# A change to a kernel

A Trainium2 kernel in raw Bass. Each change is traced through the code before it is run; then its result is given, and at the end why.

## The inputs

From the reference program:

~~~python
D_MODEL = 1024
BATCH = 1
SEQ = 2048
DEPTH = 2
DEC_BATCH = 8
DEC_SEQ = 16
PAST_LEN = 256
CHUNK = 64
N_A_LAYERS = DEPTH // 2
N_B_LAYERS = DEPTH - N_A_LAYERS
CONV_WIDTH = 3
D_CONV = D_MODEL
N_HEADS = 16
HEAD_DIM = 64
D_ATTN = N_HEADS * HEAD_DIM
Q_BLOCK = 128
EPS = 1e-6
kernel_name = "yoco_shortconv_stickbreaking_step"
_drawn_inputs = setup_inputs
def setup_inputs(seed: int = 0) -> dict:
    key = jax.random.key(seed)
    ks = jax.random.split(key, 20)
    f32 = jnp.float32
    nrm = lambda k, shape, s: jax.random.normal(k, shape, f32) * s
    return {
        "x_prompt": nrm(ks[0], (BATCH, SEQ, D_MODEL), 1.0),
        "x_sample": nrm(ks[1], (DEC_BATCH, DEC_SEQ, D_MODEL), 1.0),
        "state_conv": nrm(ks[2], (N_A_LAYERS, DEC_BATCH, CONV_WIDTH - 1, D_CONV), 1.0),
        "cache_k": nrm(ks[3], (DEC_BATCH, PAST_LEN, N_HEADS, HEAD_DIM), 1.0),
        "cache_v": nrm(ks[4], (DEC_BATCH, PAST_LEN, N_HEADS, HEAD_DIM), 1.0),
        "a_norm_pre": 1.0 + nrm(ks[5], (N_A_LAYERS, D_MODEL), 0.02),
        "a_w_in": nrm(ks[6], (N_A_LAYERS, D_MODEL, 4 * D_CONV), D_MODEL ** -0.5),
        "a_conv_w": nrm(ks[7], (N_A_LAYERS, CONV_WIDTH, D_CONV), CONV_WIDTH ** -0.5),
        "a_w_out": nrm(ks[8], (N_A_LAYERS, D_CONV, D_MODEL), D_CONV ** -0.5),
        "a_norm_post": 1.0 + nrm(ks[9], (N_A_LAYERS, D_MODEL), 0.02),
        "kv_norm": 1.0 + nrm(ks[10], (D_MODEL,), 0.02),
        "w_k": nrm(ks[11], (D_MODEL, D_ATTN), D_MODEL ** -0.5),
        "w_v": nrm(ks[12], (D_MODEL, D_ATTN), D_MODEL ** -0.5),
        "b_norm_pre": 1.0 + nrm(ks[13], (N_B_LAYERS, D_MODEL), 0.02),
        "b_w_in": nrm(ks[14], (N_B_LAYERS, D_MODEL, 2 * D_ATTN), D_MODEL ** -0.5),
        "b_w_out": nrm(ks[15], (N_B_LAYERS, D_ATTN, D_MODEL), D_ATTN ** -0.5),
        "b_norm_post": 1.0 + nrm(ks[16], (N_B_LAYERS, D_MODEL), 0.02),
    }
def setup_inputs(seed=0):
    import zlib
    import numpy as np
    out = dict(_drawn_inputs(seed))
    spreads = {}
    factors = {'a_norm_post': 3.278, 'kv_norm': 2.886, 'b_norm_pre': 4.149, 'b_norm_post': 4.945}
    for name, (base, spread) in spreads.items():
        noise = np.random.default_rng([zlib.crc32(name.encode()), seed]).standard_normal(out[name].shape)
        drawn = base * np.exp(spread * noise) if base else spread * noise
        out[name] = __import__('jax').numpy.asarray(drawn.astype(out[name].dtype))
    for name, factor in factors.items():
        out[name] = (out[name] * factor).astype(out[name].dtype)
    return out
~~~

## The kernel

This version passes the check below. Parts that the changes do not touch are left out, as marked.

~~~python
import concourse.bass as bass
from concourse import mybir
from contextlib import ExitStack
import itertools
import numpy as np
F32 = mybir.dt.float32
F32R = mybir.dt.float32r
ALU = mybir.AluOpType
ACT = mybir.ActivationFunctionType
P = 128
D = 1024
KT = D // P
SEQ = 2048
NB, NQ = 8, 16
T = SEQ + NB * NQ
NT = T // P
PAST = 256
H, HD = 16, 64
SCALE = HD ** -0.5
EPS = 1e-6
CW = 3
GROUPS = [(0, 512), (512, 512), (1024, 384), (1408, 384), (1792, 384)]
NG = len(GROUPS)
QT = SEQ // P
QG = 4
NGQ = QT // QG
MASKED = -1e30
def nothing(*_):
    pass
def token_tiles(eng, first, second, third=nothing, slots=2):
    def step(j, k):
        at = lambda k: (j + k // slots, k % slots)
# ... lines 33 to 50 left out
def apart(eng, passed):
    eng.sem_inc(passed, 1)
# ... lines 53 to 55 left out
def make_tools(nc, ctx):
    def sb(name, shape, dt=F32):
        return ctx.enter_context(nc.sbuf_tensor(name, shape, dt))
    def pb(name, shape):
        return ctx.enter_context(nc.psum_tensor(name, shape, F32))
    sems = []
    def sem(name):
        sems.append(nc.alloc_semaphore(name))
        return sems[-1]
    def give_back():
        nc.clear_and_free_semaphores(sems)
        nc.all_engine_barrier()
    ctx.callback(give_back)
# ... lines 69 to 75 stand in the diff
        x_in = sb("n_x", [P, S, D])
        xs = sb("n_xs", [P, S, D])
        junk = sb("n_junk", [P, D])
        ss = sb("n_ss", [P, S])
# ... lines 80 to 85 left out
        eps_set, ident_loaded, consts_loaded = sem("n_eps_set"), sem("n_ident_loaded"), sem("n_consts_loaded")
        raw_loaded, gain_loaded, next_loaded = sem2("n_raw_loaded"), sem("n_gain_loaded"), sem("n_next_loaded")
        hi_ready, scaled, split = sem("n_w_hi"), sem("n_w_scaled"), sem("n_w_split")
        projected, passed, warm = sem("n_projected"), sem("n_passed"), sem("n_warm")
        HK = KT // 2
        raw, _, _, (gain, _) = room
        block = ctx.enter_context(nc.Block())
        @block.sync
        def _(sp):
            def load(j, s):
                sp.wait_ge(xs_ready[s], j)
                if is_sample(j, s, S):
                    src = x_sample
                else:
                    src = x_prompt[bass.ds((S * j + s) * P, P), :]
                sp.dma_start(x_in[:, s, :], src).then_inc(x_loaded[s], 16)
            for t in range(S):
                load(0, t)
                if t == 0:
                    sp.dma_start(ident[:, :], ident_in).then_inc(ident_loaded, 16)
            for m in range(2):
                sp.dma_start(raw[:, m, :, :], order[m][0](0)).then_inc(raw_loaded[m], 16)
# ... lines 108 to 111 left out
            for dst, src in consts:
                sp.dma_start(dst, src, allow_slow_non_contiguous=True).then_inc(consts_loaded, 16)
            sp.wait_ge(consts_loaded, 16 * len(consts))
        @block.gpsimd
        def _(pool):
            load_gains(pool, [gain], [gain_in], gain_loaded)
            pool.wait_ge(gain_loaded, 16)
            for s in range(2):
# ... lines 120 to 123 left out
                pool.dma_start(raw[:, s, :, :], order[2 + s][0](0)).then_inc(next_loaded, 16)
            pool.wait_ge(next_loaded, 32)
        @block.scalar
        def _(act):
            act.wait_ge(eps_set, 1)
            act.activation(std[:, 0:1], epsb[:, :], ACT.Sqrt).then_inc(warm, 1)
            act.wait_ge(warm, 1)
            def sums(j, s):
# ... lines 132 to 136 left out
                act.activation(std[:, s:s + 1], ss[:, s:s + 1], ACT.Sqrt, scale=1.0 / D,
                               bias=epsb[:, :]).then_inc(std_ready[s], 1)
            def high(j, s):
                t = S * j + s
                for h in range(2):
                    act.wait_ge(turned[h], t + 1 + S * h)
                    act.activation(xh[:, h * HK:(h + 1) * HK, bass.ds(t * P, P)], ps[:, h, :, :],
                                   ACT.Copy).then_inc(hi_done[h], 1)
            token_tiles(act, sums, high, slots=S)
        @block.vector
        def _(dve):
            dve.memset(epsb[:, :], EPS).then_inc(eps_set, 1)
            def scale(j, s):
# ... lines 150 to 153 left out
                dve.tensor_scalar(xs[:, s, :], x_in[:, s, :], rstd[:, s:s + 1], None,
                                  ALU.mult).then_inc(xs_ready[s], 1)
            def low(j, s):
                t = S * j + s
                at = bass.ds(t * P, P)
                for h in range(2):
                    half = slice(h * HK, (h + 1) * HK)
                    dve.wait_ge(hi_done[h], t + 1)
# ... lines 162 to 170 stand in the diff
            pe.wait_ge(ident_loaded, 16)
            def project_group(g, kt0, kt1):
                a, n = GROUPS[g]
                if kt0 == 0:
# ... lines 175 to 177 left out
                mm = project(pe, pg[g][:, 0:n], room[1][0], room[2][0], xh, xl, a, n, kt0, kt1)
                if kt1 == KT:
                    mm.then_inc(projected, 1)
            for t in range(NT):
                j, s = divmod(t, S)
                pe.wait_ge(xs_ready[s], j + 1)
                for h in range(2):
                    wait_past(pe, lo_done[h], t)
                    for i in range(HK):
                        kt = h * HK + i
                        mm = pe.transpose(ps[:, h, i, :], xs[:, s, kt * P:(kt + 1) * P], ident[:, :])
                    mm.then_inc(turned[h], 1)
# ... lines 190 to 195 left out
def stream_room(nc, ctx, tag, n_gains):
    new = lambda name, shape, dt=F32: ctx.enter_context(nc.sbuf_tensor(tag + name, shape, dt))
# ... lines 198 to 205 left out
    for tile, src in zip(gains, sources):
# ... lines 207 to 255 left out
def project(pe, out, w_h, w_l, x_h, x_l, a, n, kt0=0, kt1=KT):
    for kt in range(kt0, kt1):
# ... lines 258 to 260 left out
        mm = pe.matmul(out, w_l[:, kt, :], x_h[:, kt, r], start=False, stop=(kt == KT - 1))
    return mm
def phase_conv(nc, order, room, pg, st_rows, cw_all, ident, xh, xl, y_t, y_stored, e_stored, conv_p, conv_s):
    with ExitStack() as ctx:
        sb, pb, sem, sem2 = make_tools(nc, ctx)
# ... lines 266 to 278 left out
        passed = sem("c_passed")
# ... lines 280 to 301 left out
        def _(pe):
            for c in range(KT):
                mm = pe.transpose(pm[:, 0, c * 16:(c + 1) * 16], st_rows[:, c * P:(c + 1) * P],
# ... lines 305 to 307 left out
            def projections(c, first_m):
                for m in range(first_m, 4):
                    s = m % 2
                    pe.wait_ge(w_ready[s], 2 * c + m // 2 + 1)
                    for g, (a, n) in enumerate(GROUPS):
                        pe.wait_ge(evac[(m - 1) % 4], NG * c + g + 1)
                        mm = project(pe, pg[g][:, 0:n], wh[s], wl[s], xh, xl, a, n)
# ... lines 315 to 319 left out
            for c in range(KT):
                mm = pe.transpose(pm[0:18, c // 4, (c % 4) * P:(c % 4 + 1) * P], edge[:, c, :], ident[:, :])
# ... lines 322 to 389 left out
def out_weights(nc, ctx, tag):
    wh = ctx.enter_context(nc.sbuf_tensor(tag + "wh", [P, KT, D], F32R))
    at = (nc.sbuf_base + 31) // 32 * 32
# ... lines 393 to 399 left out
X_PARTS = [(0, 2 * i, 2 * i + 2) for i in range(FIRST_PARTS)] + [(1, 0, KT // 2), (1, KT // 2, KT)]
X_PARTS += [(g, 0, KT) for g in range(2, NG)]
def split_high(act, x32, xh, x_hi, first, end):
    for g, k0, k1 in X_PARTS[first:end]:
        a, n = GROUPS[g]
        act.activation(xh[:, k0:k1, a:a + n], x32[:, k0:k1, a:a + n], ACT.Copy).then_inc(x_hi, 1)
def split_low(dve, x32, xh, xl, x_hi, x_lo, first, end):
    for i in range(first, end):
        g, k0, k1 = X_PARTS[i]
# ... lines 409 to 412 left out
def phase_out(nc, tag, y_t, y_stored, e_stored, w_out, post_gain, x_prompt, x_sample, ident, epsb, out_prompt, out_sample,
              x32, xh, xl, x_hi, x_lo, stored, begin_next):
    with ExitStack() as ctx:
        sb, pb, sem, sem2 = make_tools(nc, ctx)
# ... lines 417 to 431 left out
        consts, passed = sem(tag + "consts"), sem(tag + "passed")
# ... lines 433 to 440 left out
        def _(sp):
            def load_y(j, s):
                sp.dma_start(y_in[:, s, :, :], y_view[:, :, bass.ds((2 * j + s) * P, P)]).then_inc(y_loaded[s], 16)
            def load(j, s):
# ... lines 445 to 448 left out
                src = x_sample if is_sample(j, s) else x_prompt[bass.ds((2 * j + s) * P, P), :]
# ... lines 450 to 461 left out
        def _(pool):
            def store(j, s):
                pool.wait_ge(summed[s], j + 1)
                apart(pool, passed)
                dst = out_sample if is_sample(j, s) else out_prompt[bass.ds((2 * j + s) * P, P), :]
# ... lines 467 to 471 left out
        def _(act):
# ... lines 473 to 493 left out
            def keep(j, s):
# ... lines 495 to 579 left out
VW = 512
NVH = D // VW
# ... lines 582 to 585 left out
        sb, pb, sem, sem2 = make_tools(nc, ctx)
        sb("v_x_room", [P, KT * T])
        room = whole_room(sb, "v_", room)
        raw, wh, wl, (gain_kv, gain_b) = room
        hi = sb("v_hi", [P, 2, 512], F32R)
        lo = sb("v_lo", [P, 512], F32R)
# ... lines 592 to 594 left out
        vh = at_top("v_vh", [P, KT, VW], F32R, 0)
        vl, v_raw = (at_top("v_" + n, [P, KT, VW], dt, KT * VW * 4) for n, dt in (("vl", F32R), ("v_raw", F32)))
        pg = [pb(f"v_pg{g}", [P, 512]) for g in range(NG)]
# ... lines 598 to 600 left out
        passed, passed_sp = sem("v_passed"), sem("v_passed_sp")
# ... lines 602 to 605 left out
        v_loaded, v_hi, v_ready = sem2("v_v_loaded", KT), sem("v_v_hi"), sem("v_v_ready")
# ... lines 607 to 609 left out
        NV = NVH * NT
# ... lines 611 to 839 left out
Z_W = 512
ORDER = list(reversed(range(NGQ)))
UNITS = [(g, kp) for g in ORDER for kp in reversed(range(g + 1))]
# ... lines 843 to 846 left out
LEAD = 3800
PE_AT, ACT_AT, DVE_AT, POOL_AT, SP_AT = 0, 0, 600, 900, 1000
ZS, TS, US, KS, PS, AS, LAG = 2, 3, 4, 4, 8, 4, 2
# ... lines 850 to 854 left out
TOP_SIZE, EARLY_SIZE = 16 * SEQ, 8 * SEQ + 4 * (SEQ - FIRST_Q)
# ... lines 856 to 873 left out
PIECE_AT = run_up(piece_width(n) for n in range(N_PIECE))
# ... lines 875 to 903 left out
    for at, gx, m, part in chunks(pr):
# ... lines 905 to 916 left out
        self.top = top
        self.q, self.kh, self.kl = (at_top("a_" + n, [P, SEQ], F32R, at)
                                    for n, at in (("q0", Q_AT), ("kh0", KH_AT), ("kl0", KL_AT)))
# ... lines 920 to 924 left out
        for dst, top, bottom in self.sources:
# ... lines 926 to 937 left out
        _, top, bottom = self.sources[0]
        for part, src in ((slice(0, HD), top), (slice(HD, P), bottom)):
            sp.dma_start(self.q[part, 0:FIRST_Q].bitcast(F32), src[0:HD, 0:FIRST_Q]).then_inc(loaded, 16)
def phase_attend(nc, x_d, qz_v, w_room, qh_t, ql_t, kh_t, kl_t, sz_t, v_prompt, ident, oa_t, ob_t,
                 late, at_top, early, o_stored, ahead):
    with ExitStack() as ctx:
        sb, pb, sem, sem2 = make_tools(nc, ctx)
# ... lines 945 to 952 left out
        v_in = sb("a_v_in", [P, 2, QT, HD])
        a = sb("a_a", [P, US, QG, Z_W])
        keep = sb("a_keep", [P, KS, Z_W + 1])
        prod = sb("a_prod", [P, PS, Z_W + 2])
        ath = sb("a_ath", [P, AS, QG * P], F32R)
        atl = sb("a_atl", [P, AS, QG * P], F32R)
# ... lines 959 to 965 left out
        restart = pb("a_restart", [P, Z_W])
        assert nc.sbuf_base <= early.top - (TOP_SIZE - EARLY_SIZE)
        passed, passed_sp, q_rest = sem("a_passed"), sem("a_passed_sp"), sem("a_q_rest")
        qk_loaded, v_loaded = sem2("a_qk_loaded"), sem2("a_v_loaded")
        v_hi, v_ready = sem2("a_v_hi"), sem2("a_v_ready")
        z_ready, z_used, scanned, weighted = (sem("a_" + n) for n in ("z_ready", "z_used", "scanned", "weighted"))
        t_ready, at_hi, at_split, av_done = (sem("a_" + n) for n in ("t_ready", "at_hi", "at_split", "av_done"))
        ends_set, restart_set, o_read = sem("a_ends_set"), sem("a_restart_set"), sem("a_o_read")
# ... lines 974 to 1015 left out
        def _(sp):
# ... lines 1017 to 1021 left out
            def load_v(pr, hh):
                cols = bass.ds((2 * pr + hh) * HD, HD)
# ... lines 1024 to 1034 left out
            def do(what, pr, hh, n):
                last = is_pair(pr, NPAIR - 1)
                if what == "out":
# ... lines 1038 to 1040 left out
                    rows, at = bass.ds((2 * pr + hh) * HD, HD), slice(g * QG * P, (g + 1) * QG * P)
# ... lines 1042 to 1112 left out
        def _(pe):
# ... lines 1114 to 1131 left out
            def multiply(pr, hh, b):
                u, j = BLOCKS[b]
                c0, kb = block_from(b), QG * UNITS[u][1] + j
# ... lines 1135 to 1143 left out
            def value(pr, hh, b):
# ... lines 1145 to 1152 left out
                for q in range(block_from(b) // P, QG):
                    mm = pe.transpose(pt[:, turn_slot(hh, b), q * P:(q + 1) * P],
# ... lines 1155 to 1159 left out
            def chunk(pr, gx, m, part):
# ... lines 1161 to 1170 left out
                for k in range(PART_KT):
# ... lines 1172 to 1175 left out
                    mm = pe.matmul(pq[:, 0:n], wl[m][:, kt, :], x_h, start=False, stop=(kt == KT - 1))
# ... lines 1177 to 1191 left out
        def _(act):
            act.sem_inc(z_used, ZS)
            def score(pr, hh, n):
# ... lines 1195 to 1201 left out
                act.activation(keep[:, n % KS, 0:w], pz[:, n % ZS, 0:w], ACT.Sigmoid,
                               scale=-SCALE).then_inc(z_used, 1)
# ... lines 1204 to 1286 left out
        def _(pool):
# ... lines 1288 to 1296 left out
            def split_v(pr, hh):
                pool.wait_ge(v_loaded[hh], 16 * (pr + 1))
                apart(pool, passed)
                pool.tensor_copy(v2[hh][:, :, 0, :], v_in[:, hh, :, :]).then_inc(v_hi[hh], 1)
                pool.wait_ge(v_hi[hh], pr + 1)
                pool.tensor_tensor(v2[hh][:, :, 1, :], v_in[:, hh, :, :], v2[hh][:, :, 0, :].bitcast(F32),
                                   ALU.subtract).then_inc(v_ready[hh], 1)
# ... lines 1304 to 1335 left out
class Ahead:
# ... lines 1337 to 1350 left out
    def load_keys(self, sp, b):
        for kb in range(PAST // P):
            sp.dma_start(self.k_in[:, kb, :], self.cache_k[b, kb * P:(kb + 1) * P, :]).then_inc(self.k_loaded, 16)
    def load_sample(self, sp):
        self.load_keys(sp, 0)
        for dst, src in zip(self.new, self.new_from):
            sp.dma_start(dst[:, :, :], feature_major(src)[:, :, SEQ:T]).then_inc(self.new_loaded, 16)
    def load_y(self, sp, u, s):
        tok = bass.ds((QT - 1 - u) * P, P)
        for i, v in enumerate(self.y_from):
            sp.dma_start(self.y_in[:, s, i, :, :], feature_major(v)[:, :, tok]).then_inc(self.y_loaded[s], 16)
    def load_x(self, sp, u, s):
        sp.dma_start(self.x_io[:, s, :], self.x1[bass.ds((QT - 1 - u) * P, P), :]).then_inc(self.x_loaded[s], 16)
    def load_heads(self, sp, u, kts):
        tok = slice((QT - 1 - u) * P, (QT - u) * P)
        for i, v in enumerate(self.y_from[:2]):
            sp.dma_start(self.y_in[:, u, i, kts, :], feature_major(v)[:, kts, tok]).then_inc(self.y_loaded[u], 16)
    def load_tile(self, sp, u):
        tok = slice((QT - 1 - u) * P, (QT - u) * P)
        self.load_heads(sp, u, slice(0, KT - 1))
        sp.dma_start(self.y_in[:, u, 2, :, :], feature_major(self.y_from[2])[:, :, tok]).then_inc(self.y_loaded[u], 16)
# ... lines 1372 to 1378 stand in the diff
        NK, KB = PAST + NQ, PAST // P
        HP = KT // 2
# ... lines 1381 to 1386 stand in the diff
        y_loaded, x_loaded = ahead.y_loaded, ahead.x_loaded
        wh = sb("g_wh", [P, KT, D], F32R)
        gain = sb("g_gain", [P, D])
        yh, yl = ([at_weights(f"g_{n}{s}", [P, KT, P], F32R, (2 * i + s) * KT * P * 4) for s in range(2)]
                  for i, n in enumerate(("yh", "yl")))
# ... lines 1392 to 1406 stand in the diff
        w_hi, w_lo = sem("g_w_hi"), sem("g_w_lo")
        gain_loaded, passed, passed_sp = sem("g_gain_loaded"), sem("g_passed"), sem("g_passed_sp")
        y_sum, y_whole, y_hi, y_lo = sem2("g_y_sum"), sem2("g_y_whole"), sem2("g_y_hi"), sem2("g_y_lo")
        stored = sem2("g_stored")
        mm_done, squared, std_ready, rstd_ready = (sem("g_mm_done"), sem("g_squared"), sem("g_std_ready"),
                                                   sem("g_rstd_ready"))
        normed, summed = sem("g_normed"), sem("g_summed")
# ... lines 1414 to 1420 stand in the diff
        assert NB == KT and QT == 2 * NB
        def rounds(first, end):
            for r in range(first, end):
# ... lines 1424 to 1429 left out
            step(NB - 1)
        def is_step(j, *which):
            return isinstance(j, int) and j in which
# ... lines 1433 to 1441 stand in the diff
                    apart(sp, passed_sp)
                    ahead.load_y(sp, 2 * j + 3, 1)
                if not is_step(j, 0):
                    sp.wait_ge(stored[1], 16 * j)
# ... lines 1446 to 1453 stand in the diff
                if not is_step(j, NB - 1):
                    ahead.load_x(sp, 2 * j + 2, 0)
                else:
                    sp.dma_start(x_io[:, 0, :], ahead.x1[SEQ:T, :]).then_inc(x_loaded[0], 16)
                if not is_step(j, NB - 2, NB - 1):
                    sp.wait_ge(k_turned, NROUND * j + 2 * NROUND)
                    apart(sp, passed_sp)
                    ahead.load_keys(sp, j + 2)
                if not is_step(j, NB - 1):
                    sp.wait_ge(y_lo[0], j + 2)
                    apart(sp, passed_sp)
                    if is_step(j, NB - 2):
                        sp.dma_start(y_in[:, 0, 2, :, :], feature_major(ahead.y_from[2])[:, :, SEQ:T])\
                          .then_inc(y_loaded[0], 16)
                    else:
                        ahead.load_y(sp, 2 * j + 4, 0)
            load_v(0)
            sp.dma_start(gain[:, :], post_gain.partition_broadcast(P)).then_inc(gain_loaded, 16)
            sp.wait_ge(k_turned, NROUND)
            ahead.load_keys(sp, 1)
            for s in range(2):
                sp.wait_ge(o_stored[s], 32 * H * NGQ // 2)
            sp.wait_ge(y_lo[0], 1)
            ahead.load_y(sp, 2, 0)
            steps(sp, step)
        @block.gpsimd
        def _(pool):
            def pads(b):
                at_b = bass.ds(b * NQ, NQ)
                for top in range(2):
                    rows = slice(top * HD, (top + 1) * HD)
                    for pad, q in ((pad_h, qh), (pad_l, ql)):
                        pool.tensor_copy(pad[rows, :, :].rearrange("p f (i r) -> p f i r", r=PAD)
                                         [:, :, :, top * NQ:(top + 1) * NQ],
                                         q[rows, :, at_b].rearrange("p (f i) t -> p f i t", f=2)).then_inc(small, 1)
                    pool.wait_ge(small, 6 * b + 2 * (top + 1))
# ... lines 1490 to 1495 stand in the diff
                dst = out_sample if is_step(j, NB) else out_prompt[bass.ds((QT - 1 - s - 2 * j) * P, P), :]
                pool.dma_start(dst, x_io[:, s, :]).then_inc(stored[s], 16)
            def step(j):
                if not is_step(j, 0):
                    store(j - 1, 1)
                if not is_step(j, NB - 1):
                    pool.wait_ge(z_ready, 2 * j + 2)
                    apart(pool, passed)
# ... lines 1504 to 1516 stand in the diff
            pool.wait_ge(stored[0], 16 * (NB + 1))
            pool.wait_ge(stored[1], 16 * NB)
        @block.tensor
        def _(pe):
# ... lines 1521 to 1526 left out
            def half(j, s, n):
# ... lines 1528 to 1530 left out
                for kt in range(KT):
                    mm = products(s, n, kt)
                if n == 1:
                    mm.then_inc(mm_done, 1)
            def turn_keys(b, first, end):
# ... lines 1536 to 1542 stand in the diff
                    for i in range(4):
                        cols = slice((i0 + i) * P, (i0 + i + 1) * P)
                        mm = pe.transpose(pka[:, slot, i, :], k_in[:, kb, cols], ident[:, :])
                    mm.then_inc(k_turned, 1)
            def score(b):
                pe.wait_ge(small, 6 * (b + 1))
                pe.wait_ge(k_lo, NROUND * (b + 1))
                for f in range(2):
                    if not is_step(b, 0):
                        pe.wait_ge(picked, 2 * HP * (b - 1) + HP * (f + 1))
                    for i in range(HP):
                        hi, lo = (pad[:, f, i * P:(i + 1) * P] for pad in (pad_h, pad_l))
                        kh, kl = (kt[:, HP * f + i, :] for kt in (kth, ktl))
# ... lines 1556 to 1563 stand in the diff
                else:
# ... lines 1565 to 1581 stand in the diff
                    pe.wait_ge(picked, 2 * HP * b + HP * (f + 1))
                    pe.transpose(pka[:, f, 0, :], own[:, f, :], ident[:, :]).then_inc(o_turned, 1)
            def step(j):
                if is_step(j, 0):
                    for kt in range(KT):
                        pe.wait_ge(w_lo, kt + 1)
                        for s, n in ((0, 0), (0, 1), (1, 0)):
                            pe.wait_ge(y_lo[s], 1)
                            mm = products(s, n, kt)
                            if kt == KT - 1 and (s, n) == (0, 1):
                                mm.then_inc(mm_done, 1)
# ... lines 1593 to 1612 left out
                if not is_step(j, 0):
# ... lines 1614 to 1620 left out
        def _(act):
            def high_keys(b, first, end):
                for r, slot, kb, i0 in rounds(first, end):
                    act.wait_ge(k_turned, NROUND * b + r + 1)
                    act.activation(kth[:, i0:i0 + 4, kb * P:(kb + 1) * P], pka[:, slot, :, :],
                                   ACT.Copy).then_inc(k_hi, 1)
# ... lines 1627 to 1639 stand in the diff
                    for top in range(2):
                        rows = slice(top * HD, (top + 1) * HD)
                        mine = pka[rows, f, 0, :].rearrange("p (i g q) -> p i g q", g=2, q=NQ)[:, :, top, :]
                        act.activation(o_t[rows, HP * f:HP * (f + 1), bass.ds(b * NQ, NQ)], mine,
                                       ACT.Copy).then_inc(o_read, 1)
            def high(j, s):
                act.wait_ge(y_whole[s], j + 1)
                if not is_step(j, 0):
                    act.wait_ge(mm_done, 2 * j + s - 1)
                act.activation(yh[s][:, :, :], y_in[:, s, 0, :, :], ACT.Copy).then_inc(y_hi[s], 1)
            def rms(j, s):
                u = 2 * j + s
                act.wait_ge(mm_done, u + 1)
                if not is_step(j, 0) or s == 1:
# ... lines 1654 to 1656 left out
                act.activation(std[:, s:s + 1], ss[:, s:s + 1], ACT.Sqrt, scale=1.0 / D,
                               bias=epsb[:, :]).then_inc(std_ready, 1)
            def high_weights(first, end):
                for kt in range(first, end):
                    act.wait_ge(w_loaded[kt], 16)
                    act.activation(wh[:, kt, :], raw[:, kt, :], ACT.Copy).then_inc(w_hi, 1)
# ... lines 1663 to 1687 left out
        def _(dve):
            def low_keys(b, first, end):
                for r, slot, kb, i0 in rounds(first, end):
                    cols = slice(kb * P, (kb + 1) * P)
                    dve.wait_ge(k_hi, NROUND * b + r + 1)
                    dve.tensor_tensor(ktl[:, i0:i0 + 4, cols], pka[:, slot, :, :],
                                      kth[:, i0:i0 + 4, cols].bitcast(F32), ALU.subtract).then_inc(k_lo, 1)
# ... lines 1695 to 1704 stand in the diff
                    for i in range(HP):
                        rows = slice(2 * NQ * i, 2 * NQ * (i + 1))
                        dve.tensor_copy(own[rows, f, :], pzo[rows, f, i * P:(i + 1) * P]).then_inc(picked, 1)
            def whole(j, s):
                y = y_in[:, s, 0, :, :]
                dve.wait_ge(y_loaded[s], 48 * (j + 1) + 32)
                dve.tensor_tensor(y, y, y_in[:, s, 1, :, :], ALU.add).then_inc(y_sum[s], 1)
                dve.wait_ge(y_sum[s], j + 1)
                dve.tensor_tensor(y, y, y_in[:, s, 2, :, :], ALU.mult).then_inc(y_whole[s], 1)
            def whole_sample():
                dve.wait_ge(y_loaded[0], 48 * NB + 32 + 16)
                dve.wait_ge(o_read, 4 * NB)
                dve.tensor_tensor(y_in[:, 0, 0, :, :], o_t[:, :, :], y_in[:, 0, 2, :, :], ALU.mult)                   .then_inc(y_whole[0], 1)
            def low(j, s):
                dve.wait_ge(y_hi[s], j + 1)
                dve.tensor_tensor(yl[s][:, :, :], y_in[:, s, 0, :, :], yh[s][:, :, :].bitcast(F32),
                                  ALU.subtract).then_inc(y_lo[s], 1)
            def tail(j, s):
# ... lines 1723 to 1726 left out
                dve.scalar_tensor_tensor(xn[:, :], ph[:, s, :], rstd[:, s:s + 1], gain[:, :],
                                         ALU.mult, ALU.mult).then_inc(normed, 1)
                dve.wait_ge(normed, u + 1)
                dve.wait_ge(x_loaded[s], 16 * (j + 1))
                dve.tensor_tensor(x_io[:, s, :], xn[:, :], x_io[:, s, :], ALU.add).then_inc(summed, 1)
            def low_weights(first, end):
                for kt in range(first, end):
                    dve.wait_ge(w_hi, kt + 1)
                    dve.tensor_tensor(wl[:, kt, :], raw[:, kt, :],
                                      wh[:, kt, :].bitcast(F32), ALU.subtract).then_inc(w_lo, 1)
            def step(j):
# ... lines 1738 to 1743 stand in the diff
                if not is_step(j, NB - 1):
                    low_keys(j + 1, 2, NROUND)
                pick(j)
                if not is_step(j, NB - 1):
# ... lines 1748 to 1751 left out
            whole(0, 0)
            low_keys(0, 0, NROUND)
            whole(0, 1)
            low(0, 0)
# ... lines 1756 to 1761 stand in the diff
            steps(dve, step)
            whole_sample()
            low(NB, 0)
            tail(NB - 1, 1)
# ... lines 1766 to 1772 stand in the diff
    kp, vp, ks, vs = heads(k_prompt), heads(v_prompt), heads(k_sample), heads(v_sample)
    def scratch(name, shape):
        return nc.dram_tensor(name, shape, F32, kind="Internal").ap()
    y_t, qh_t, ql_t, kh_t, kl_t, sz_t, oa_t, ob_t = (
        scratch(n, [D, T]) for n in ("y_t", "qh_t", "ql_t", "kh_t", "kl_t", "sz_t", "oa_t", "ob_t"))
    x1 = scratch("x1", [T, D])
    x_d = scratch("x_d", [NGX, P, KT, 2, PW])
    with ExitStack() as ctx:
# ... lines 1781 to 1789 stand in the diff
        at_weights = lambda name, shape, dt, at: nc.alloc_sbuf_tensor_at(name, shape, dt, offset=w_at + at)
        at_top = lambda name, shape, dt, at: nc.alloc_sbuf_tensor_at(name, shape, dt,
                                                                     offset=top - (TOP_SIZE - EARLY_SIZE) + at)
        y_stored, e_stored = sem2("c_y_stored", NG), sem("c_e_stored")
        early = Early(sem, sem2, at_top, top, qh_t, ql_t, kh_t, kl_t)
        with ExitStack() as act_ctx:
            slab_at = (nc.sbuf_base + 31) // 32 * 32
            act_ctx.enter_context(nc.sbuf_tensor("slab", [P, KT * T], F32))
            at_slab = lambda name, dt: nc.alloc_sbuf_tensor_at(name, [P, KT, T], dt, offset=slab_at)
            with ExitStack() as conv_ctx:
                new = lambda name, shape, dt=F32: conv_ctx.enter_context(nc.sbuf_tensor(name, shape, dt))
                xh, st_rows, cw_all = new("a_xh", [P, KT, T], F32R), new("st_rows", [NB * 2, D]), new("cw_all", [P, KT, CW])
                xl = at_slab("a_xl", F32R)
                room = whole_room(new, "c_", w_room)
                order = conv_order(a_w_in[0], room)
# ... lines 1805 to 1812 stand in the diff
                           conv_s[0].rearrange("b w d -> (b w) d"))
            x32, xl = at_slab("b_x32", F32), at_slab("b_xl", F32R)
            xh = nc.alloc_sbuf_tensor_at("b_xh", [P, KT, T], F32R, offset=(nc.sbuf_base + 31) // 32 * 32)
            x_hi, x_lo, x1_stored = sem("b_x_hi"), sem("b_x_lo"), sem2("x1_stored")
# ... lines 1817 to 1820 left out
            phase_out(nc, "f_", y_t, y_stored, e_stored, a_w_out[0], a_norm_post[0], xp, xsm, ident, epsb, x1[0:SEQ, :],
                      x1[SEQ:T, :], x32, xh, xl, x_hi, x_lo, x1_stored, begin_next=lambda pool, sem: begin_stream(
                          pool, w_room, first, [kv_norm, b_norm_pre[0]], sem, "f_next_",
                          sem("f_next_split")))
            phase_keys(nc, k_v, w_v, qz_v, w_room, ident, x32, xh, xl, x_hi, x_lo, x1_stored, x_d, qh_t, ql_t, kh_t,
                       kl_t, kp, vp, ks, vs, early, at_top)
        late_at = (nc.sbuf_base + 31) // 32 * 32
        ctx.enter_context(nc.sbuf_tensor("late", [P, LATE_SIZE // 4], F32))
        late = lambda name, shape, dt, at: nc.alloc_sbuf_tensor_at(name, shape, dt, offset=late_at + at)
        o_stored = sem2("a_o_stored")
        ahead = Ahead(sem, sem2, late, at_top, qh_t, ql_t, kh_t, kl_t, cache_k.rearrange("b t h d -> b t (h d)"), oa_t,
# ... lines 1832 to 1838 stand in the diff
_OUTS = [(1, SEQ, D), (NB, NQ, D), (1, 1, 2, D), (1, NB, 2, D), (1, SEQ, H, HD), (1, SEQ, H, HD),
         (NB, NQ, H, HD), (NB, NQ, H, HD)]
def kernel(**inputs):
    import concourse.bacc as bacc
    from concourse.bass_utils import run_bass_kernel_spmd
# ... lines 1844 to 1850 stand in the diff
    build(nc, *args)
    r = run_bass_kernel_spmd(nc, [{"in_" + n: a for n, a in arrays.items()}], core_ids=[0])
    return tuple(r.results[0][f"out_{i}"] for i in range(len(_OUTS)))
~~~

## The check

Each version is built for the chip and then run in the instruction-level simulator with its race detector on. The run must end, and the outputs must be finite and agree with the reference within bounds. A version can fail by a data race, a semaphore race, a deadlock, NaN or inf, wrong values, a read of memory that it has not written, or a refusal by the build. The simulator fills memory that was never written with NaN and refuses most reads of bytes that still belong to an earlier tile. The race detector takes semaphore waits and drains, with what follows from them, as order. Queue order serves between TensorE's matmuls and transposes, except in the row-tile case below; on another engine it does not order a compute instruction's write after an earlier compute instruction's read, whatever the distance. It also counts as data races, when nothing orders them, two engines on one PSUM bank and 32-partition quadrant, reads included; two matmuls from different row tiles of one tiling mode into one bank and quadrant; and two Pool instructions in which different Q7 cores both read or both write the same 16 partitions, the cores being counted from each operand's start partition. A wait on an engine's compute instruction covers its earlier compute instructions. Most reads of SBUF or PSUM bytes last written under another tensor's name are refused, padding included.

## Change 1, to the kernel above

~~~diff
--- before.py
+++ after.py
@@ -69,7 +69,7 @@
     def sem2(name, n=2):
         return [sem(f"{name}{i}") for i in range(n)]
     return sb, pb, sem, sem2
-def phase_norm_in(nc, x_prompt, x_sample, ident, ident_in, epsb, xh, xl, consts, rounded, order, gain_in, room, pg):
+def phase_norm_in(nc, x_prompt, x_sample, ident, ident_in, epsb, xh, xl, consts, order, gain_in, room, pg):
     with ExitStack() as ctx:
         sb, pb, sem, sem2 = make_tools(nc, ctx)
         S = 4
@@ -162,9 +162,6 @@
                     dve.tensor_tensor(xl[:, half, at], ps[:, h, :, :], xh[:, half, at].bitcast(F32),
                                       ALU.subtract).then_inc(lo_done[h], 1)
             token_tiles(dve, scale, low, slots=S)
-            dve.wait_ge(consts_loaded, 16 * len(consts))
-            for dst, src in rounded:
-                dve.tensor_copy(dst[:, :], src[:, :])
         @block.tensor
         def _(pe):
             pe.sem_inc(turned[1], S)
@@ -1372,7 +1369,7 @@
         self.load_x(sp, u, u)
 def feature_major(ap):
     return ap.rearrange("(kt p) t -> p kt t", p=P)
-def phase_finish(nc, ahead, at_weights, top, cache_v, v_sample, ident, epsb, identr, mask_r, o_stored, post_gain,
+def phase_finish(nc, ahead, at_weights, top, cache_v, v_sample, ident, epsb, first_s, o_stored, post_gain,
                  out_prompt, out_sample):
     with ExitStack() as ctx:
         sb, pb, sem, sem2 = make_tools(nc, ctx)
@@ -1381,6 +1378,7 @@
         W = HP * P
         PAD = P + 2 * NQ
         NROUND = KB * KT // 4
+        KEYS_AT = [kb * P for kb in range(KB)] + [NK - P]
         raw, wl, k_in, y_in, x_io = ahead.raw, ahead.wl, ahead.k_in, ahead.y_in, ahead.x_io
         qh, ql, knh, knl = ahead.new
         w_loaded, k_loaded, new_loaded = ahead.w_loaded, ahead.k_loaded, ahead.new_loaded
@@ -1392,15 +1390,23 @@
         xn = sb("g_xn", [P, D])
         ss, std, rstd = (sb("g_" + n, [P, 2]) for n in ("ss", "std", "rstd"))
         pad_h, pad_l = (sb(f"s_{n}", [P, 2, HP * PAD], F32R) for n in ("pad_h", "pad_l"))
-        v_in = sb("s_v_in", [P, KB, D])
-        vn_in = sb("s_vn_in", [NQ, D])
+        NV = KB + 1
+        v_at = (nc.sbuf_base + 31) // 32 * 32
+        sb("s_v_room", [P, NV * D])
+        v_in, vl = (nc.alloc_sbuf_tensor_at("s_" + n, [P, NV, D], dt, offset=v_at)
+                    for n, dt in (("v_in", F32), ("vl", F32R)))
+        vh = sb("s_vh", [P, NV, D], F32R)
         kth, ktl = (sb(f"s_{n}", [P, KT, NK], F32R) for n in ("kth", "ktl"))
         a = sb("s_a", [P, 2, NK])
-        keep = sb("s_keep", [P, 2, NK])
-        prod = sb("s_prod", [P, 2, NK + 1])
-        at = [sb(f"s_at{f}", [P, KB + 1, P]) for f in range(2)]
+        at_at = (nc.sbuf_base + 31) // 32 * 32
+        sb("s_at_room", [P, 4 * NV * P])
+        shared = lambda name, shape, dt, at: nc.alloc_sbuf_tensor_at(name, shape, dt, offset=at_at + at)
+        keep, prod = (shared("s_" + n, [P, 2, NK], F32, i * 2 * NK * 4) for i, n in enumerate(("keep", "prod")))
+        ath, atl = ([shared(f"s_{n}{f}", [P, NV, P], F32R, (2 * i + f) * NV * P * 4) for f in range(2)]
+                    for i, n in enumerate(("ath", "atl")))
+        restart = sb("s_restart", [P, NK])
         own = sb("s_own", [P, 2, P])
-        o_t = sb("s_o_t", [P, KT, P])
+        o_t = qh
         ph = pb("g_ph", [P, 2, D])
         pzo = pb("s_pzo", [P, 2, W])
         pka = pb("s_pka", [P, 2, 4, P])
@@ -1414,7 +1420,8 @@
         v_loaded, cleared, small = sem("s_v_loaded"), sem("s_cleared"), sem("s_small")
         k_turned, k_hi, k_lo = sem("s_k_turned"), sem("s_k_hi"), sem("s_k_lo")
         z_ready, z_used, scanned, weighted = sem("s_z_ready"), sem("s_z_used"), sem("s_scanned"), sem("s_weighted")
-        a_turned, at_ready, av_done = sem("s_a_turned"), sem("s_at_ready"), sem("s_av_done")
+        v_open, v_hi, v_ready, restart_set = sem("s_v_open"), sem("s_v_hi"), sem("s_v_ready"), sem("s_restart_set")
+        a_turned, at_hi, at_ready, av_done = sem("s_a_turned"), sem("s_at_hi"), sem("s_at_ready"), sem("s_av_done")
         picked, o_turned, o_read = sem("s_picked"), sem("s_o_turned"), sem("s_o_read")
         assert nc.sbuf_base <= top - (TOP_SIZE - EARLY_SIZE)
         block = ctx.enter_context(nc.Block())
@@ -1433,9 +1440,11 @@
         @block.sync
         def _(sp):
             def load_v(b):
+                sp.wait_ge(v_open, b + 1)
+                apart(sp, passed_sp)
                 for kb in range(KB):
                     sp.dma_start(v_in[:, kb, :], cache_v[b, kb * P:(kb + 1) * P, :]).then_inc(v_loaded, 16)
-                sp.dma_start(vn_in[:, :], v_sample[bass.ds(b * NQ, NQ), :]).then_inc(v_loaded, 16)
+                sp.dma_start(v_in[P - NQ:P, KB, :], v_sample[bass.ds(b * NQ, NQ), :]).then_inc(v_loaded, 16)
             def step(j):
                 if not is_step(j, NB - 1):
                     sp.wait_ge(y_lo[1], j + 1)
@@ -1446,8 +1455,6 @@
                     apart(sp, passed_sp)
                     ahead.load_x(sp, 2 * j + 1, 1)
                 if not is_step(j, NB - 1):
-                    sp.wait_ge(av_done, 2 * j + 2)
-                    apart(sp, passed_sp)
                     load_v(j + 1)
                 sp.wait_ge(stored[0], 16 * j + 16)
                 apart(sp, passed_sp)
@@ -1490,6 +1497,13 @@
                     apart(pool, passed)
                 for dst, src in ((kth, knh), (ktl, knl)):
                     pool.tensor_copy(dst[:, :, PAST:NK], src[:, :, at_b]).then_inc(small, 1)
+            def split_v(b):
+                pool.wait_ge(v_loaded, 16 * NV * (b + 1))
+                apart(pool, passed)
+                pool.tensor_copy(vh[:, :, :], v_in[:, :, :]).then_inc(v_hi, 1)
+                pool.wait_ge(v_hi, b + 1)
+                pool.tensor_tensor(vl[:, :, :], v_in[:, :, :], vh[:, :, :].bitcast(F32),
+                                   ALU.subtract).then_inc(v_ready, 1)
             def store(j, s):
                 pool.wait_ge(summed, 2 * j + s + 1)
                 apart(pool, passed)
@@ -1504,13 +1518,25 @@
                     pool.wait_ge(small, 6 * j + 6)
                     apart(pool, passed)
                     pads(j + 1)
+                if not is_step(j, NB - 1):
+                    pool.wait_ge(av_done, 2 * j + 2)
+                    pool.memset(v_in[:, KB, :], 0.0).then_inc(v_open, 1)
                 store(j, 0)
+                if not is_step(j, NB - 1):
+                    split_v(j + 1)
+            pool.memset(v_in[:, KB, :], 0.0).then_inc(v_open, 1)
             for pad in (pad_h, pad_l):
                 pool.memset(pad[:, :, :].bitcast(F32), 0.0).then_inc(cleared, 1)
-            pool.memset(prod[:, :, NK:NK + 1], 1.0).then_inc(cleared, 1)
+            pool.memset(a[:, :, NK - 1:NK], 0.0).then_inc(cleared, 1)
             pool.wait_ge(cleared, 3)
             pool.wait_ge(new_loaded, 64)
             pads(0)
+            for s in range(2):
+                pool.wait_ge(o_stored[s], 32 * H * NGQ // 2)
+            apart(pool, passed)
+            pool.memset(restart[:, 0:PAST], 0.0).then_inc(restart_set, 1)
+            pool.tensor_copy(restart[:, PAST:NK], first_s[:, :]).then_inc(restart_set, 1)
+            split_v(0)
             steps(pool, step)
             store(NB - 1, 1)
             store(NB, 0)
@@ -1536,7 +1562,7 @@
                 if first == 0:
                     pe.wait_ge(k_loaded, 16 * KB * (b + 1))
                     if not is_step(b, 0):
-                        pe.wait_ge(at_ready, 4 * b)
+                        pe.wait_ge(at_ready, 2 * b)
                 for r, slot, kb, i0 in rounds(first, end):
                     if r >= 2:
                         pe.wait_ge(k_lo, NROUND * b + r - 1)
@@ -1556,8 +1582,8 @@
                         o = pzo[:, f, 0:NK]
                         pe.matmul(o, hi, kh, start=(i == 0), stop=False)
                         pe.matmul(o, hi, kl, start=False, stop=False)
-                        pe.matmul(o, lo, kh, start=False, stop=False)
-                    pe.matmul(pzo[:, f, PAST:NK], identr[:, :], mask_r[:, :], start=False, stop=True)                        .then_inc(z_ready, 1)
+                        mm = pe.matmul(o, lo, kh, start=False, stop=(i == HP - 1))
+                    mm.then_inc(z_ready, 1)
             def turn_weights(b):
                 if not is_step(b, 0):
                     pe.wait_ge(o_read, 4 * b)
@@ -1565,17 +1591,20 @@
                     pe.wait_ge(k_lo, NROUND)
                 for f in range(2):
                     pe.wait_ge(weighted, 2 * b + f + 1)
-                    for kb in range(KB):
-                        pe.transpose(pka[:, f, kb, :], a[:, f, kb * P:(kb + 1) * P], ident[:, :])
-                    pe.transpose(pka[0:NQ, f, KB, :], a[:, f, PAST:NK], ident[:, :]).then_inc(a_turned, 1)
+                    for kb, k0 in enumerate(KEYS_AT):
+                        mm = pe.transpose(pka[:, f, kb, :], a[:, f, k0:k0 + P], ident[:, :])
+                    mm.then_inc(a_turned, 1)
             def weigh(b):
-                pe.wait_ge(v_loaded, 16 * (KB + 1) * (b + 1))
+                pe.wait_ge(v_ready, b + 1)
                 for f in range(2):
-                    pe.wait_ge(at_ready, 4 * b + 2 * (f + 1))
+                    pe.wait_ge(at_ready, 2 * b + f + 1)
                     cols = slice(f * W, (f + 1) * W)
-                    for kb in range(KB):
-                        pe.matmul(pzo[:, f, :], at[f][:, kb, :], v_in[:, kb, cols], start=(kb == 0), stop=False)
-                    pe.matmul(pzo[:, f, :], at[f][0:NQ, KB, :], vn_in[:, cols], start=False, stop=True)                        .then_inc(av_done, 1)
+                    o = pzo[:, f, :]
+                    for kb in range(NV):
+                        pe.matmul(o, ath[f][:, kb, :], vh[:, kb, cols], start=(kb == 0), stop=False)
+                        pe.matmul(o, ath[f][:, kb, :], vl[:, kb, cols], start=False, stop=False)
+                        mm = pe.matmul(o, atl[f][:, kb, :], vh[:, kb, cols], start=False, stop=(kb == NV - 1))
+                    mm.then_inc(av_done, 1)
             def turn_out(b):
                 pe.wait_ge(k_lo, NROUND * ((b + 2) if not is_step(b, NB - 1) else NB))
                 for f in range(2):
@@ -1627,13 +1656,12 @@
             def squash(b):
                 for f in range(2):
                     act.wait_ge(z_ready, 2 * b + f + 1)
-                    act.activation(a[:, f, :], pzo[:, f, 0:NK], ACT.Sigmoid, scale=SCALE)
+                    act.activation(a[:, f, 0:NK - 1], pzo[:, f, 0:NK - 1], ACT.Sigmoid, scale=SCALE)
                     act.activation(keep[:, f, :], pzo[:, f, 0:NK], ACT.Sigmoid, scale=-SCALE).then_inc(z_used, 1)
             def weights(b):
                 for f in range(2):
                     act.wait_ge(a_turned, 2 * b + f + 1)
-                    act.activation(at[f][:, 0:KB, :], pka[:, f, 0:KB, :], ACT.Copy).then_inc(at_ready, 1)
-                    act.activation(at[f][0:NQ, KB, :], pka[0:NQ, f, KB, :], ACT.Copy).then_inc(at_ready, 1)
+                    act.activation(ath[f][:, :, :], pka[:, f, 0:NV, :], ACT.Copy).then_inc(at_hi, 1)
             def out(b):
                 for f in range(2):
                     act.wait_ge(o_turned, 2 * b + f + 1)
@@ -1695,10 +1723,16 @@
             def scan(b):
                 for f in range(2):
                     dve.wait_ge(z_used, 2 * b + f + 1)
-                    dve.tensor_tensor_scan(prod[:, f, 0:NK][:, ::-1], keep[:, f, :][:, ::-1],
-                                           keep[:, f, :][:, ::-1], 1.0, ALU.mult, ALU.bypass).then_inc(scanned, 1)
+                    dve.tensor_tensor_scan(prod[:, f, :][:, ::-1], keep[:, f, :][:, ::-1],
+                                           restart[:, ::-1], 0.0, ALU.mult, ALU.add).then_inc(scanned, 1)
                     dve.wait_ge(scanned, 2 * b + f + 1)
-                    dve.tensor_tensor(a[:, f, :], a[:, f, :], prod[:, f, 1:NK + 1], ALU.mult).then_inc(weighted, 1)
+                    dve.tensor_tensor(a[:, f, 0:NK - 1], a[:, f, 0:NK - 1], prod[:, f, 1:NK],
+                                      ALU.mult).then_inc(weighted, 1)
+            def low_weighted(b):
+                for f in range(2):
+                    dve.wait_ge(at_hi, 2 * b + f + 1)
+                    dve.tensor_tensor(atl[f][:, :, :], pka[:, f, 0:NV, :], ath[f][:, :, :].bitcast(F32),
+                                      ALU.subtract).then_inc(at_ready, 1)
             def pick(b):
                 for f in range(2):
                     dve.wait_ge(av_done, 2 * b + f + 1)
@@ -1738,6 +1772,7 @@
                 if not is_step(j, 0):
                     tail(j - 1, 1)
                     low(j, 1)
+                low_weighted(j)
                 if not is_step(j, NB - 1):
                     low_keys(j + 1, 0, 2)
                 tail(j, 0)
@@ -1756,6 +1791,7 @@
             low(0, 1)
             low_weights(0, KT // 2)
             dve.wait_ge(cleared, 3)
+            dve.wait_ge(restart_set, 2)
             scan(0)
             low_weights(KT // 2, KT)
             dve.wait_ge(gain_loaded, 16)
@@ -1766,7 +1802,7 @@
             tail(NB, 0)
 def build(nc, x_prompt, x_sample, state_conv, cache_k, cache_v, a_norm_pre, a_w_in, a_conv_w, a_w_out,
           a_norm_post, kv_norm, w_k, w_v, b_norm_pre, b_w_in, b_w_out, b_norm_post, ident_in,
-          mask_s_in, y_prompt, y_sample, conv_p, conv_s, k_prompt, v_prompt, k_sample, v_sample):
+          first_s_in, y_prompt, y_sample, conv_p, conv_s, k_prompt, v_prompt, k_sample, v_sample):
     flat = lambda ap: ap.rearrange("b t d -> (b t) d")
     heads = lambda ap: ap.rearrange("b t h d -> (b t) (h d)")
     xp, xsm, yp, ysm = flat(x_prompt), flat(x_sample), flat(y_prompt), flat(y_sample)
@@ -1781,9 +1817,7 @@
         sb, pb, sem, sem2 = make_tools(nc, ctx)
         ident = sb("ident", [P, P])
         epsb = sb("eps", [P, 1])
-        mask_s = sb("mask_s", [P, NQ])
-        identr = sb("identr", [P, P], F32R)
-        mask_sr = sb("mask_sr", [P, NQ], F32R)
+        first_s = sb("first_s", [P, NQ])
         w_at = (nc.sbuf_base + 31) // 32 * 32
         w_room = stream_room(nc, ctx, "w_", 2)
         top = (nc.sbuf_top - EARLY_SIZE) // 32 * 32
@@ -1805,8 +1839,8 @@
                 consts = [(st_rows[:, :], state_conv[0].rearrange("b w d -> (b w) d"))]
                 consts += [(cw_all[:, :, w], a_conv_w[0, w].rearrange("(c p) -> p c", p=P)) for w in range(CW)]
                 pg = [conv_ctx.enter_context(nc.psum_tensor(f"c_pg{g}", [P, 512], F32)) for g in range(NG)]
-                consts += [(mask_s[:, :], mask_s_in)]
-                phase_norm_in(nc, xp, xsm, ident, ident_in, epsb, xh, xl, consts, [(identr, ident), (mask_sr, mask_s)],
+                consts += [(first_s[:, :], first_s_in)]
+                phase_norm_in(nc, xp, xsm, ident, ident_in, epsb, xh, xl, consts,
                               order, a_norm_pre[0], room, pg)
                 phase_conv(nc, order, room, pg, st_rows, cw_all, ident, xh, xl, y_t, y_stored, e_stored,
                            conv_p[0, 0],
@@ -1832,7 +1866,7 @@
                       ob_t, sz_t, b_w_out[0], x1)
         phase_attend(nc, x_d, qz_v, w_room, qh_t, ql_t, kh_t, kl_t, sz_t, vp, ident, oa_t, ob_t,
                      late, at_top, early, o_stored, ahead)
-        phase_finish(nc, ahead, at_weights, top, cache_v.rearrange("b t h d -> b t (h d)"), vs, ident, epsb, identr, mask_sr,
+        phase_finish(nc, ahead, at_weights, top, cache_v.rearrange("b t h d -> b t (h d)"), vs, ident, epsb, first_s,
                      o_stored, b_norm_post[0], yp, ysm)
 _INS = ["x_prompt", "x_sample", "state_conv", "cache_k", "cache_v", "a_norm_pre", "a_w_in", "a_conv_w",
         "a_w_out", "a_norm_post", "kv_norm", "w_k", "w_v", "b_norm_pre", "b_w_in", "b_w_out", "b_norm_post"]
@@ -1844,7 +1878,7 @@
     nc = bacc.Bacc("TRN2", target_bir_lowering=False, num_devices=1)
     arrays = {name: np.ascontiguousarray(inputs[name]) for name in _INS}
     arrays["ident"] = np.eye(P, dtype=np.float32)
-    arrays["mask_s"] = np.where(np.arange(NQ)[None, :] >= np.arange(P)[:, None] % NQ, MASKED, 0.0)\
+    arrays["first_s"] = np.where(np.arange(NQ)[None, :] == np.arange(P)[:, None] % NQ, 1.0, 0.0)\
         .astype(np.float32)
     args = [nc.dram_tensor("in_" + n, a.shape, F32, kind="ExternalInput").ap() for n, a in arrays.items()]
     args += [nc.dram_tensor(f"out_{i}", s, F32, kind="ExternalOutput").ap() for i, s in enumerate(_OUTS)]
~~~

### Trace

1. The diff, hunk by hunk.
- `phase_norm_in` loses `rounded`, and the DVE wait and copies that made `identr` and `mask_sr`.
- `phase_finish` takes `first_s`. `KEYS_AT` is [0, 128, 144], since NK = 272.
- Buffers: `v_in` and `vl` share one [P,3,1024] room and `vh` is new. `keep`/`prod` share a 6144-byte room with `ath`/`atl`. `restart` is new and `o_t = qh`.
- Semaphores: `v_open`, `v_hi`, `v_ready`, `restart_set` and `at_hi` are added, and `at_ready` now counts 2 per batch.
- SP: `load_v` waits on `v_open`, and the new V rows go to partitions 112..127 of slot 2.
- Pool: adds `split_v`, the memset of slot 2, the column of `a`, and `restart`.
- PE: the mask matmul goes, a third full transpose replaces the partial one, and `weigh` does three products per slot.
- ACT: `a` is written for 271 columns, and there is one `ath` copy per f.
- DVE: the scan uses `restart`, and `low_weighted` is added.
- `build` and `kernel`: the mask becomes a one-hot at column p % 16.

2. Does the scan give the same weights? The reversed scan is state = state*`keep` + `restart`, started at 0. For q = 0 the one is at column 256: `prod[257..271]` = 0 and `prod[256]` = 1. `a[255]` is multiplied by `prod[256]` = 1 and `a[256]` by `prod[257]` = 0. For q = 15 the one is at 271, so `a[270]` gets 1. Column 271 is masked for every q, and `a[:, :, NK - 1:NK]` is zero. This is the old mask's rule (key >= q excluded), without -1e30. Values agree.

3. Is a key counted twice? Slot 2 holds keys 144..271, and 144..255 also sit in slot 1. Rows 0..111 of `v_in[:, 2, :]` are zero by the memset, and row 112 pairs with key 144+112 = 256, the first new one. The overlap adds a finite weight times zero. `vh` and `vl` of those rows are zero too.

4. V flow for b = 0. Pool memsets slot 2 (`v_open` 1), SP waits for 1, three DMAs bring `v_loaded` to 48, and `split_v(0)` waits for 16*3*1 = 48. The DMA into rows 112..127 is ordered after the memset. For b = 4, `v_open` reaches 5 after `av_done` 8, which covers PE's reads of `vh` and `vl` of b = 3. The DMAs follow, then `v_loaded` 240 releases `split_v(4)`. The last is b = 7: `v_open` 8, `v_loaded` 384. Pool's overwrite of `vh` descends from `av_done` through `v_open` and `v_loaded`. In-place `vl` reads `v_in` at the same addresses after `pool.wait_ge(v_hi, b + 1)`. PE reads `vl`, last written as `vl`; the next round writes `v_in` over it before reading `v_in`. Names hold. All Pool operands here start at partition 0 and are in SBUF.

5. Does the new Pool wait make a cycle? In step j Pool waits `av_done` 2j+2 before `store(j, 0)`. `weigh(j)` needs `v_ready` j+1, given at the end of Pool's step j-1 after `store(j-1, 0)`, and `at_ready` from `low_weighted(j)`, which stands before `tail(j, 0)`. SP reaches `load_v(j + 1)` before its wait on `stored[0]` 16j+16, and before that needs only `stored[1]` 16j, which is Pool's first act in step j. No printed edge closes a loop. PE's and ACT's step bodies are partly left out.

6. PSUM. `pka[:, f]` is one 2 KiB bank per f. ACT reads it into `ath`, then DVE reads it after `at_hi` 2b+f+1: separated. The next PE write is `turn_keys(b+1)`, behind `at_ready` 2(b+1), which is both halves of b. The old count 4b was two per half, so 2b matches. `pzo[:, f, :]` is written by `weigh` after `at_ready`, long after ACT's score reads. Score's group starts at i = 0 and stops on the last product, and `z_ready` rides on it.

7. `o_t = qh`. `load_sample` DMAs F32 scratch into `self.new` with no bitcast, while the F32R `q` load needs one, so `qh` appears to be F32 and no rounding enters `o_t`. `out(b)` writes columns 16b..16b+15. `pads(b)` read them before `small`, which precedes `score(b)`. `pads(b+1)` reads other columns. `whole_sample` reads all 128 columns after `o_read` 32.

8. The shared room, in bytes: `keep` f0 0..1087, f1 1088..2175; `prod` f0 2176..3263, f1 3264..4351; `ath0` 0..1535, `ath1` 1536..3071, `atl0` 3072..4607, `atl1` 4608..6143. `ath0` overlaps `keep` f1. ACT writes `ath0` after `a_turned` 2b+1, which on its own needs only `weighted` 2b+1. DVE's f = 1 scan may still read `keep` f1. What else orders it?
 For b = 0, DVE runs `scan(0)` and then `low_weights(KT // 2, KT)`. PE's step 0 opens with `pe.wait_ge(w_lo, kt + 1)` up to 8, which covers the whole of `scan(0)` if `turn_weights(0)` follows it, as the printed opening of `step` suggests.
 For b = 4, `low(4, 1)` on DVE follows `scan(4)` and increments `y_lo[1]` to 5. A PE half of tile (4, 1), as step 0 has one, before `turn_weights(4)` would order it; so would `low(4, 0)` placed after the scan. Those lines are left out. This stays the open risk.

9. `atl0` overlaps `prod` f1, read by DVE itself, where queue order is no help. For j >= 1, `tail(j-1, 1)` before `low_weighted(j)` has `dve.wait_ge(normed, u + 1)` on DVE's own later instruction, which covers `scan(j)`. For j = 0 it is again the `w_lo` route. `ath1` and `atl1` follow `weighted` 2b+2. The next `keep` write waits on `z_ready` of `score(b+1)`, which stands behind `weigh(b)` on PE.

10. First reads. `cleared` reaches 3 (two pads and the column of `a`), and DVE waits 3. PE reads column 271 after `weighted`, which descends from it. `restart` is written in two parts, 0..255 and 256..271, and DVE waits `restart_set` 2. `first_s` is in `consts`, and SP still waits for all of them, so the removed DVE wait guarded only the removed copies. Pool waits for `o_stored` before `restart`, `vh` and everything after. Whether other moved buffers touch bytes that those stores read depends on omitted allocations.

11. Space: V adds 12288 bytes, `restart` 1088 and the room 6144 in place of 7432. `o_t` gives back 4096, and the constants about 576. The net is near 7.4 KB, and the total cannot be formed from the printed lines.

12. Weighing. Arithmetic, counts, banks and names close. The riskiest new access is ACT's write of `ath0` over `keep` f1. In step 0 `pe.wait_ge(w_lo, kt + 1)` closes it, and later the `y_lo` waits of the halves would, in lines not shown. The forecast is a pass, with a data race there as the chief alternative.

Verdict before the run: it passes the check (chance of passing: 66 in 100).

### Result

The version failed with a data race.

~~~text
RaceCondition: Single-core race (core 0)
WRITE(s_ath0_27170) without proper synchronization with prior op READ(s_keep_27168) which is DVE instruction #1920, but this WRITE is only synchronized with DVE instructions through #1919.
Prior Instruction I-28739 : DVE TensorScalarPtr wait:S[s_z_used]>=4 out=[dt.float32@s_prod_27169_set+543:[[544, 128], [-1, 272]]] in=[dt.float32@s_keep_27168_set+543:[[544, 128], [-1, 272]], 0, dt.float32@s_restart_set+271:[[272, 128], [-1, 272]]] op0=AluOpType.mult reverse0=False op1=AluOpType.add reverse1=False apply_transpose=False is_tensor_scalar_addr=False is_scalar_tensor_tensor=True is_tensor_tensor_scan=True negate_second_output=False  update:S[s_scanned]++1
Current Instruction I-28491 : ACT Activation wait:S[s_a_turned]>=R[Activation_tmp_28488] out=[dt.float32r@s_ath0_27170_set:[[384, 128], [1, 384]]] in=[dt.float32@s_pka_set:[[1024, 128], [1, 384]], 0, 1, 0] func=ActivationFunctionType.Copy  update:S[s_at_hi]++1
~~~

## Trying a fix

Step 8 found this: `s_z_used>=4` marks `scan(1)`, f = 1, as #1920, reading `keep` f1; `ath0` descends only from `weighted` 3, #1919. Waiting for `weighted` 2b+2 before either half's transposes covers it, and step 9's `atl0` over `prod` f1 too.

~~~diff
--- before.py
+++ after.py
@@ -1590,6 +1590,6 @@
                 else:
                     pe.wait_ge(k_lo, NROUND)
+                pe.wait_ge(weighted, 2 * b + 2)
                 for f in range(2):
-                    pe.wait_ge(weighted, 2 * b + f + 1)
                     for kb, k0 in enumerate(KEYS_AT):
                         mm = pe.transpose(pka[:, f, kb, :], a[:, f, k0:k0 + P], ident[:, :])
~~~

Both scans and multiplies of batch b now precede `a_turned` 2b+1, hence `ath0`, `at_hi` and `atl0`. `scan(b)` waits on `z_used` and its own `scanned`, never on `a_turned`, so no cycle should arise. No buffer or count grows. The remaining risk is a later race hidden by this one, in the shared room or among moved buffers; a pass is likely. Chance of passing: 83 in 100.

The patched version passed the check.

The pass confirms that waiting for both halves' multiplies closes the reported pair; no run tested `atl0` over `prod` f1 alone, and the patched version was not run on a chip. It cures the fault with somewhat more order than needed: the f = 0 transposes, which touch no shared byte, give up their overlap with the f = 1 scan and multiply. The same wait in ACT's `weights(b)` would leave them free.

## Why change 1 failed

The deciding rule is the check's: waits and drains make order, and a wait on an engine's compute instruction covers that engine's earlier compute instructions. Before the change `keep` and `at` had buffers of their own, so a wait per half was enough.

The Trainium skill's architecture overview calls unsynchronised concurrent access to one memory a real hazard. The reversed scan reads the overlapped columns last, so a late scan on a chip could take turned weights for `keep` values. Whether the timing ever does so is not run.

The trace in hindsight. Step 8 found the exact pair, gave the bytes correctly and stated that `a_turned` 2b+1 "on its own needs only `weighted` 2b+1". It then let b = 4 rest on a supposed edge: "A PE half of tile (4, 1), as step 0 has one, before `turn_weights(4)` would order it". No printed line gives that edge, and the message shows none in force at b = 1.

The printed waits already showed a per-half handshake guarding an overlay that crosses halves. The b = 0 route through `w_lo` covers the first trip at most. Step 12 turned the conjecture into the closing reason, "later the `y_lo` waits of the halves would", and ranked the race second.

Step 9 took the same `w_lo` route for `atl0` over `prod` f1 at j = 0. The message reports nothing on that pair, and in the patched version `weighted` 2b+2 reaches it through `a_turned` and `at_hi`.

Step 5 is false where it says that SP "before that needs only `stored[1]` 16j": the printed `sp.wait_ge(y_lo[1], j + 1)` also stands before `load_v(j + 1)`. The passing run shows that this wait closes no cycle.

To carry over. When buffers with per-half handshakes are overlaid in one SBUF room, compute which half's bytes each write covers and require that it is ordered after every earlier access to those bytes (after a compute access by a wait on it, by a wait on a later compute instruction of its engine or by a drain there, directly or through other waits), on a middle trip as well as the first.
